# GDN phase: column-tiled token sums, a thin split-weight gate-logit product, and two overlapping head recurrences with deeper small buffers

A Trainium2 kernel in Tile, reviewed for correctness before it was run.

## The reference

~~~python
import math
import jax, jax.numpy as jnp
from jax import lax
import numpy as np
D_MODEL = 1024
BATCH = 1
SEQ = 512
DEPTH = 2
N_A_LAYERS = DEPTH // 2
N_B_LAYERS = DEPTH - N_A_LAYERS
GDN_HEADS = 8
GDN_DK = 128
GDN_DV = 128
GDN_QK_WIDTH = GDN_HEADS * GDN_DK
GDN_V_WIDTH = GDN_HEADS * GDN_DV
GDN_CONV = 4
GDN_CHUNK = 64
GDN_IN_WIDTH = 2 * GDN_QK_WIDTH + 2 * GDN_V_WIDTH + 2 * GDN_HEADS
FOX_HEADS = 16
FOX_HD = 64
FOX_WIDTH = FOX_HEADS * FOX_HD
FOX_QBLOCK = 128
KV_WIDTH = 2 * FOX_WIDTH + FOX_HEADS
D_FF = int(math.ceil(8 * D_MODEL / 3 / 256) * 256)
RMS_EPS = 1e-6
kernel_name = "yoco_gdn_fox_hybrid"
def rms_norm(x, w):
    xf = x.astype(jnp.float32)
    y = xf * lax.rsqrt(jnp.mean(xf * xf, axis=-1, keepdims=True) + RMS_EPS)
    return (y * w.astype(jnp.float32)).astype(x.dtype)
def l2_normalize(x):
    xf = x.astype(jnp.float32)
    return xf * lax.rsqrt(jnp.sum(xf * xf, axis=-1, keepdims=True) + RMS_EPS)
def causal_depthwise_conv_silu(x, w):
    k_width = w.shape[0]
    y = lax.conv_general_dilated(
        x, w[:, None, :].astype(x.dtype), window_strides=(1,), padding=[(k_width - 1, 0)],
        dimension_numbers=("NWC", "WIO", "NWC"), feature_group_count=x.shape[-1])
    return jax.nn.silu(y)
def gated_delta_rule_chunked(q, k, v, g, beta):
    b_sz, t_len, n_h, d_k = q.shape
    d_v = v.shape[-1]
    c = GDN_CHUNK
    n_c = t_len // c
    def to_chunks(a):
        return a.reshape(b_sz, n_c, c, n_h, *a.shape[3:]).swapaxes(2, 3)
    qc, kc, vc, gc, bc = map(to_chunks, (q, k, v, g, beta))
    G = jnp.cumsum(gc, axis=-1)
    causal = jnp.tril(jnp.ones((c, c), dtype=bool))
    strict = jnp.tril(jnp.ones((c, c), dtype=bool), -1)
    diff = G[..., :, None] - G[..., None, :]
    decay_mat = jnp.where(causal, jnp.exp(jnp.where(causal, diff, 0.0)), 0.0)
    kk = jnp.einsum("bnhcd,bnhsd->bnhcs", kc, kc)
    a_strict = jnp.where(strict, bc[..., :, None] * kk * decay_mat, 0.0)
    rhs = jnp.concatenate([bc[..., None] * kc * jnp.exp(G)[..., None], bc[..., None] * vc], axis=-1)
    sol = lax.linalg.triangular_solve(a_strict, rhs, left_side=True, lower=True, unit_diagonal=True)
    w_c, u_c = sol[..., :d_k], sol[..., d_k:]
    a_qk = jnp.einsum("bnhcd,bnhsd->bnhcs", qc, kc) * decay_mat
    g_last = G[..., -1]
    q_dec = qc * jnp.exp(G)[..., None]
    k_dec = kc * jnp.exp(g_last[..., None] - G)[..., None]
    xs = tuple(jnp.moveaxis(a, 1, 0) for a in (q_dec, k_dec, u_c, w_c, a_qk, jnp.exp(g_last)))
    def step(state, inp):
        qg, kd, u_i, w_i, a_i, gl = inp
        v_new = u_i - jnp.einsum("bhcd,bhde->bhce", w_i, state)
        o = jnp.einsum("bhcd,bhde->bhce", qg, state) + jnp.einsum("bhcs,bhse->bhce", a_i, v_new)
        state = state * gl[..., None, None] + jnp.einsum("bhcd,bhce->bhde", kd, v_new)
        return state, o
    s0 = jnp.zeros((b_sz, n_h, d_k, d_v), jnp.float32)
    _, o = lax.scan(step, s0, xs)
    return o.transpose(1, 0, 3, 2, 4).reshape(b_sz, t_len, n_h, d_v)
def gated_deltanet_mixer(h, w_in, conv_w, a_log, dt_bias, out_norm, w_out):
    b_sz, t_len, _ = h.shape
    proj = h @ w_in
    o1 = 2 * GDN_QK_WIDTH + GDN_V_WIDTH
    o2 = o1 + GDN_V_WIDTH
    qkv = causal_depthwise_conv_silu(proj[..., :o1], conv_w)
    z = proj[..., o1:o2].reshape(b_sz, t_len, GDN_HEADS, GDN_DV)
    b_logit = proj[..., o2:o2 + GDN_HEADS]
    a_in = proj[..., o2 + GDN_HEADS:]
    q = qkv[..., :GDN_QK_WIDTH].reshape(b_sz, t_len, GDN_HEADS, GDN_DK)
    k = qkv[..., GDN_QK_WIDTH:2 * GDN_QK_WIDTH].reshape(b_sz, t_len, GDN_HEADS, GDN_DK)
    v = qkv[..., 2 * GDN_QK_WIDTH:].reshape(b_sz, t_len, GDN_HEADS, GDN_DV).astype(jnp.float32)
    q = l2_normalize(q) * (GDN_DK ** -0.5)
    k = l2_normalize(k)
    beta = jax.nn.sigmoid(b_logit.astype(jnp.float32))
    g = -jnp.exp(a_log.astype(jnp.float32)) * jax.nn.softplus(
        a_in.astype(jnp.float32) + dt_bias.astype(jnp.float32))
    o = gated_delta_rule_chunked(q, k, v, g, beta).astype(h.dtype)
    o = rms_norm(o, out_norm) * jax.nn.silu(z)
    return o.reshape(b_sz, t_len, GDN_V_WIDTH) @ w_out
def shared_kv(x, kv_norm, w_kv, b_forget):
    b_sz, t_len, _ = x.shape
    kvf = rms_norm(x, kv_norm) @ w_kv
    k = kvf[..., :FOX_WIDTH].reshape(b_sz, t_len, FOX_HEADS, FOX_HD).transpose(0, 2, 1, 3)
    v = kvf[..., FOX_WIDTH:2 * FOX_WIDTH].reshape(b_sz, t_len, FOX_HEADS, FOX_HD).transpose(0, 2, 1, 3)
    f_logit = (kvf[..., 2 * FOX_WIDTH:] + b_forget).astype(jnp.float32)
    log_f_cum = jnp.cumsum(jax.nn.log_sigmoid(f_logit), axis=1).transpose(0, 2, 1)
    return k, v, log_f_cum
def forgetting_attention_mixer(h, w_q, w_o, k, v, log_f_cum):
    b_sz, t_len, _ = h.shape
    q = (h @ w_q).reshape(b_sz, t_len, FOX_HEADS, FOX_HD).transpose(0, 2, 1, 3)
    scale = FOX_HD ** -0.5
    outs = []
    for blk in range(t_len // FOX_QBLOCK):
        s0 = blk * FOX_QBLOCK
        e = s0 + FOX_QBLOCK
        s = jnp.einsum("bhqd,bhkd->bhqk", q[:, :, s0:e], k[:, :, :e]).astype(jnp.float32) * scale
        s = s + log_f_cum[:, :, s0:e, None] - log_f_cum[:, :, None, :e]
        mask = (s0 + jnp.arange(FOX_QBLOCK))[:, None] >= jnp.arange(e)[None, :]
        p = jax.nn.softmax(jnp.where(mask, s, -jnp.inf), axis=-1)
        outs.append(jnp.einsum("bhqk,bhkd->bhqd", p.astype(v.dtype), v[:, :, :e]))
    o = jnp.concatenate(outs, axis=2)
    return o.transpose(0, 2, 1, 3).reshape(b_sz, t_len, FOX_WIDTH) @ w_o
def swiglu(h, w_in, w_out):
    gu = h @ w_in
    return (jax.nn.silu(gu[..., :D_FF]) * gu[..., D_FF:]) @ w_out
def setup_inputs(seed: int = 0) -> dict:
    key = jax.random.key(seed)
    ks = jax.random.split(key, 20)
    f32 = jnp.float32
    def w(k, shape, fan_in):
        return jax.random.normal(k, shape, f32) * (fan_in ** -0.5)
    def gain(k, shape):
        return 1.0 + 0.1 * jax.random.normal(k, shape, f32)
    x = jax.random.normal(ks[0], (BATCH, SEQ, D_MODEL), f32)
    a_init = jax.random.uniform(ks[9], (N_A_LAYERS, GDN_HEADS), f32, 1.0, 16.0)
    dt = jnp.exp(jax.random.uniform(ks[10], (N_A_LAYERS, GDN_HEADS), f32, math.log(1e-3), math.log(0.1)))
    return {
        "x": x,
        "pre_mix_norm": gain(ks[1], (DEPTH, D_MODEL)),
        "post_mix_norm": gain(ks[2], (DEPTH, D_MODEL)),
        "pre_ffn_norm": gain(ks[3], (DEPTH, D_MODEL)),
        "post_ffn_norm": gain(ks[4], (DEPTH, D_MODEL)),
        "w_ffn_in": w(ks[5], (DEPTH, D_MODEL, 2 * D_FF), D_MODEL),
        "w_ffn_out": w(ks[6], (DEPTH, D_FF, D_MODEL), D_FF),
        "gdn_w_in": w(ks[7], (N_A_LAYERS, D_MODEL, GDN_IN_WIDTH), D_MODEL),
        "gdn_conv": w(ks[8], (N_A_LAYERS, GDN_CONV, 2 * GDN_QK_WIDTH + GDN_V_WIDTH), GDN_CONV),
        "gdn_a_log": jnp.log(a_init),
        "gdn_dt_bias": dt + jnp.log(-jnp.expm1(-dt)),
        "gdn_out_norm": gain(ks[11], (N_A_LAYERS, GDN_DV)),
        "gdn_w_out": w(ks[12], (N_A_LAYERS, GDN_V_WIDTH, D_MODEL), GDN_V_WIDTH),
        "kv_norm": gain(ks[13], (D_MODEL,)),
        "w_kv": w(ks[14], (D_MODEL, KV_WIDTH), D_MODEL),
        "b_forget": 2.0 + 0.5 * jax.random.normal(ks[15], (FOX_HEADS,), f32),
        "fox_w_q": w(ks[16], (N_B_LAYERS, D_MODEL, FOX_WIDTH), D_MODEL),
        "fox_w_o": w(ks[17], (N_B_LAYERS, FOX_WIDTH, D_MODEL), FOX_WIDTH),
    }
def reference(x, pre_mix_norm, post_mix_norm, pre_ffn_norm, post_ffn_norm, w_ffn_in, w_ffn_out,
              gdn_w_in, gdn_conv, gdn_a_log, gdn_dt_bias, gdn_out_norm, gdn_w_out,
              kv_norm, w_kv, b_forget, fox_w_q, fox_w_o):
    k_sh = v_sh = c_sh = None
    for layer in range(DEPTH):
        h = rms_norm(x, pre_mix_norm[layer])
        if layer < N_A_LAYERS:
            i = layer
            mix = gated_deltanet_mixer(h, gdn_w_in[i], gdn_conv[i], gdn_a_log[i], gdn_dt_bias[i],
                                       gdn_out_norm[i], gdn_w_out[i])
        else:
            i = layer - N_A_LAYERS
            if i == 0:
                k_sh, v_sh, c_sh = shared_kv(x, kv_norm, w_kv, b_forget)
            mix = forgetting_attention_mixer(h, fox_w_q[i], fox_w_o[i], k_sh, v_sh, c_sh)
        x = x + rms_norm(mix, post_mix_norm[layer])
        f = swiglu(rms_norm(x, pre_ffn_norm[layer]), w_ffn_in[layer], w_ffn_out[layer])
        x = x + rms_norm(f, post_ffn_norm[layer])
    return x
_drawn_inputs = setup_inputs
def setup_inputs(seed=0):
    import zlib
    import numpy as np
    out = dict(_drawn_inputs(seed))
    spreads = {}
    factors = {}
    for name, (base, spread) in spreads.items():
        noise = np.random.default_rng([zlib.crc32(name.encode()), seed]).standard_normal(out[name].shape)
        drawn = base * np.exp(spread * noise) if base else spread * noise
        out[name] = __import__('jax').numpy.asarray(drawn.astype(out[name].dtype))
    for name, factor in factors.items():
        out[name] = (out[name] * factor).astype(out[name].dtype)
    return out
~~~

## The kernel before

This version passed the check below.

Parts that the change does not touch are left out, as marked.

~~~python
from contextlib import ExitStack
import numpy as np
import concourse.bass as bass
import concourse.tile as tile
from concourse import mybir
from concourse._compat import with_exitstack
from concourse.tensor_handle import DRamTensorHandle, PSumTensorHandle, SBTensorHandle
F32 = mybir.dt.float32
F32R = mybir.dt.float32r
BF16 = mybir.dt.bfloat16
AF = mybir.ActivationFunctionType
ALU = mybir.AluOpType
AX = mybir.AxisListType
P = 128
T = 512
D = 1024
KT = D // P
NC = T // P
GH = 8
FH = 16
DFF = 2816
FT = DFF // P
EPS = 1e-6
NEG = -1e30
ORDERED = {mybir.EngineType.PE, mybir.EngineType.DVE, mybir.EngineType.Activation, mybir.EngineType.Pool,
           mybir.EngineType.SP}
SLACK = 0.1
NEVER = 1e9
class Tile:
    def __init__(self, tag, index, pool, shape, dt, name, kw):
# ... lines 31 to 35 left out
        self.make = lambda: pool.tile(shape, dt, name=name, **kw)
# ... lines 37 to 40 left out
class View:
# ... lines 42 to 54 left out
    def cells(self):
        (row, n), *dims = self.proto.ap
        key = (self.proto.offset, self.proto.ap, self.proto.dtype)
        if key not in CELLS:
            b = 2 if self.proto.dtype == BF16 else 4
            at = np.zeros(1, int) + self.proto.offset % row
            for step, count in dims:
                at = (at[:, None] + step * np.arange(count)[None]).reshape(-1)
            cols = np.unique(at * b // 128)
            p0 = self.proto.offset // row
            CELLS[key] = [(q, int(c)) for q in range(p0 // 32, (p0 + n - 1) // 32 + 1) for c in cols]
        return CELLS[key]
CELLS = {}
# ... lines 68 to 85 left out
class Plan:
# ... lines 87 to 142 left out
            name = ap.tensor.name
            d = self.written.get(name, {})
            t = max([t, self.base.get(name, 0.0)] + [d.get(i, 0.0) for i in self.parts(ap)])
        return t
    def cost(self, eng, op, out, ins, kw):
        n = 1
        for d in out.shape[1:]:
            n *= d
        psum = any(bass.MemoryType.PSUM in str(a.space) for a in ins)
        if eng == "SP" or op == "dma_start":
            return n * 4 * out.shape[0] / 380e3, 2.0 if eng == "SP" else 5.0
        if eng == "PE":
            w = ins[0]
            rows, cols = w.shape[0], out.shape[0]
            if w.dtype == F32R:
                t = max(0.109, n / 2400 + 0.0135)
            elif w.dtype == BF16:
                t = n / 2400 + 0.01
            elif op == "transpose":
                t = 0.109
            elif rows <= 32:
                t = 0.026
            elif rows <= 64:
                t = 0.117
            elif cols == 64:
                t = 0.112 * n / P
            else:
                t = 2 * max(0.111, n / 1200)
            self.grid = (w.dtype == F32R, rows <= 32, rows <= 64, cols <= 64)
            return t, 0.2
        if eng == "ACT":
            m = 1
            for d in ins[0].shape[1:]:
                m *= d
            t = (m + (172 if psum else 224)) / 1200
            if not isinstance(kw.get("scale", 1.0), float):
                t += 0.09
            if kw.get("accum_out") is not None:
                t += 0.19
            return t, 0.06
        if eng == "POOL":
            if op == "memset":
                return 0.1 + n / 960, 0.06
            return (0.5 + n * 0.13 if kw.get("op") == ALU.pow else 0.1 + n * 2.28e-3), 0.06
        if op == "tensor_reduce":
            n = 1
            for d in ins[0].shape[1:]:
                n *= d
        if op == "transpose":
            return n * 2.05e-3, 0.06
        fast = op in ("tensor_copy", "tensor_scalar", "memset") and not psum
        t = (n / (2 if fast else 1) + (207 if op == "scalar_tensor_tensor" else 155)) / 960
        if op == "tensor_scalar" and n > 32:
# ... lines 196 to 239 left out
def groups_of(items):
    groups = []
    tables = [None, [], []]
    for it in items:
# ... lines 244 to 255 left out
        for views, writes in ((it.ins, False), (it.outs, True)):
            for v in views:
# ... lines 258 to 260 left out
                if t.first is None:
# ... lines 262 to 265 left out
                    if t.last and t.last.first:
                        after(t.last.first, -9.0)
                elif t.first is not g:
                    after(t.first, -9.0)
                if not t.uses or t.uses[-1] is not g:
                    t.uses.append(g)
                for c in v.cells():
                    cell = t.cells.setdefault(c, [None, []])
                    if cell[0] and not (writes and it.on == "PE" == cell[0].on):
                        after(cell[0], cell[0].late)
                    elif cell[0]:
                        after(cell[0], 0.0)
                    if writes:
# ... lines 279 to 355 left out
ROUNDS = 4
STAY = 0.0
LOG = []
@with_exitstack
def trunk(
# ... lines 361 to 366 left out
    heads: bass.AP,
    w_small: bass.AP,
    w_gdn: bass.AP,
    w_gdn_out: bass.AP,
# ... lines 371 to 379 left out
):
    nc = tc.nc
    plan = Plan()
    PE, DVE, ACT, POOL, SP = (
# ... lines 384 to 386 left out
    def pool(name, bufs=1, **kw):
        return ctx.enter_context(tc.tile_pool(name=name, bufs=bufs, **kw))
# ... lines 389 to 393 left out
    kpool = pool("work")
    spool = pool("small")
    psum = pool("psum", space=bass.MemoryType.PSUM)
    dram = pool("dram", space=bass.MemoryType.DRAM)
# ... lines 398 to 401 left out
    def t2(tag, bufs, dt=F32, p=None):
        return plan.tile(tag, bufs, (p or kpool), [P, T], dt, nm(tag))
# ... lines 404 to 407 left out
    def h_pair(dt=F32R):
        return plan.tile("h", 8, hpool, [P, 2, T], dt, nm("h"))
    def b_pair(dt=F32R):
        return plan.tile("b", 23, bpool, [P, 2, T], dt, nm("b"))
    def small(shape, tag, bufs, dt=F32):
        return plan.tile(tag, bufs, spool, shape, dt, nm(tag))
    def bank(tag, bufs):
        return plan.tile(tag, bufs, psum, [P, T], F32, nm(tag))
# ... lines 416 to 427 left out
    cst_sb = plan.tile(None, 1, const, [P, 2, P], F32, "cst_sb")
# ... lines 429 to 431 left out
    gains_sb = plan.tile(None, 1, const, [P, gains.shape[1]], F32, "gains_sb")
    heads_sb = plan.tile(None, 1, const, [P, 32], F32, "heads_sb")
    conv_sb = plan.tile(None, 1, const, [P, 24, 4], F32, "conv_sb")
    def gain(i, kt):
        return gains_sb[:, i * KT + kt : i * KT + kt + 1]
    PRE_MIX, POST_MIX, PRE_FFN, POST_FFN, KVN = 0, 2, 4, 6, 8
    onorm = gains_sb[:, 9 * KT : 9 * KT + 1]
    identb = plan.tile(None, 1, const, [P, P], BF16, "identb")
    negb = plan.tile(None, 1, const, [P, P], BF16, "negb")
    negq = plan.tile(None, 1, const, [P, P], BF16, "negq")
    SLR = plan.tile(None, 1, const, [P, P], F32R, "SLR")
    ones = plan.tile(None, 1, const, [P, P], F32, "ones")
    mhalf = plan.tile(None, 1, const, [P, NC], F32, "mhalf")
    phalf = plan.tile(None, 1, const, [P, NC], F32, "phalf")
    junk0 = plan.tile(None, 1, const, [P, 1], F32, "junk0")
# ... lines 447 to 453 left out
    def resume(e):
        t = e[2]
        for w in e[4]:
            if callable(w):
                t = max(t, w())
            elif isinstance(w, float):
                t = max(t, w)
            elif w == "done":
                t = max(t, e[5] + SLACK)
            elif w[0] == "#":
                t = max(t, plan.slot(w[1:]))
            else:
# ... lines 466 to 499 left out
    def land(pieces=1):
        i = len(landed)
        src, n, _, cols, _, _ = seq[i]
        t = plan.tile("wf", 4, wpool, [P, KT, P], F32, nm("wf"))
        landed.append(t)
        step = n // pieces
        return [lambda k=k: SP.dma_start(out=t[:, k : k + step, :cols], in_=src[:, k : k + step])
                for k in range(0, n, step)]
    def halve(pieces=1, act=ACT, dve=None):
        i = len(ready)
        _, n, eng, cols, thin, ahead = seq[i]
        t = landed[i]
        if ahead:
            hi, lo = (b_pair().rearrange("p a (b c) -> p (a b) c", c=P) for _ in range(2))
        else:
            hi = plan.tile("wh", 4, wpool, [P, KT, P], F32R, nm("wh"))
# ... lines 516 to 518 left out
        elif not thin:
            lo = plan.tile("wl", 4, wpool, [P, KT, P], F32R, nm("wl"))
            ready.append((hi[:, :, :cols], lo[:, :, :cols]))
        else:
            lo = hi[:, :, cols:]
            ready.append(hi[:, :, : 2 * cols])
        landed[i] = None
        left[i] = n * T
        index[hi.tensor.name] = i
        step = n // pieces
        def piece(k):
            a, h, l = (w[:, k : k + step, :cols] for w in (t, hi, lo))
            act.activation(h, a, AF.Copy)
            (dve or eng).tensor_tensor(out=l, in0=a, in1=f(h), op=ALU.subtract)
# ... lines 533 to 539 left out
    def next_halves():
        i = len(ready)
        landing()
        late = plan.free["DVE"] - plan.now()
        slow = late > 4.0 and used[0] < i and "n0.rs0" in signals
        for go in halve(dve=POOL if slow else DVE):
            go()
        landing()
        signal(f"half{i}")
    def halver():
        while len(ready) < len(seq):
            i = len(ready)
            if seq[i][5]:
                yield ("#b",)
            elif len(ring) > 3:
                yield (f"left{ring[-4]}",)
            yield (lambda: 0.0 if used[0] >= i else min(plan.free["DVE"], plan.free["POOL"]) - 0.4,)
# ... lines 557 to 572 left out
    MM = 0.216
    def product(ps, w, k, xp, first, last, tok=slice(0, T)):
        hi, lo = w
        PE.matmul(ps, lhsT=hi[:, k], rhs=xp[:, 0, tok], start=first, stop=False)
        PE.matmul(ps, lhsT=lo[:, k], rhs=xp[:, 0, tok], start=False, stop=False)
        PE.matmul(ps, lhsT=hi[:, k], rhs=xp[:, 1, tok], start=False, stop=last)
        spent(hi, tok.stop - tok.start)
    def thin_product(ps, w, k, xp):
        for i in range(2):
            PE.matmul(ps[0:32], lhsT=w[:, k], rhs=xp[:, i], start=k == 0 and i == 0, stop=k == KT - 1 and i == 1)
        spent(w, T)
    def products(ps, w, h, n=KT, first=True, last=True, tok=slice(0, T)):
        for k in range(n):
            yield (max(plan.base[ps.tensor.name], plan.ready(w[0][:, k], w[1][:, k], h[k][:, 0, tok], h[k][:, 1, tok])),)
            product(ps, w, k, h[k], first and k == 0, last and k == n - 1, tok)
    def split(pair, src):
        ACT.activation(pair[:, 0], src, AF.Copy)
        DVE.tensor_tensor(out=pair[:, 1], in0=src, in1=f(pair[:, 0]), op=ALU.subtract)
    HALF = (slice(0, T // 2), slice(T // 2, T))
    def accumulate(acc, src, k, tok, act=ACT, dve=DVE):
        sq = w_tile() if k else acc
        act.activation(sq[:, tok], src, AF.Square)
        if k:
            dve.tensor_tensor(out=acc[:, tok], in0=acc[:, tok], in1=sq[:, tok], op=ALU.add)
    def token_sums(ps, src, chunks):
        for c in chunks:
            PE.matmul(ps[:, c : c + 1], lhsT=src[:, ck(c)], rhs=ones[:, 0:1], start=True, stop=True)
    def token_rsqrt(acc, tok, r, use):
        cs = range(tok.start // P, tok.stop // P)
        sl = slice(cs[0], cs[-1] + 1)
        yield ("#sm", plan.ready(acc[:, tok]))
        ps = sm()
        token_sums(ps, acc, cs)
        m = small([P, NC], "tokr", 4)
        DVE.tensor_scalar(out=m[:, sl], in0=ps[:, sl], scalar1=1.0 / D, scalar2=EPS, op0=ALU.mult, op1=ALU.add)
        POOL.tensor_tensor(out=r[:, sl], in0=m[:, sl], in1=mhalf[:, sl], op=ALU.pow)
        yield ("done", "#mid")
        ps = mid()
        for c in cs:
            PE.transpose(ps[:, ck(c)], r[:, c : c + 1].broadcast_to([P, P]), ident)
        use(ps[:, tok])
    def halves_of(x, k, sets, hs, tok, act=ACT, dve=DVE):
        for (g, _), h in zip(sets, hs):
            hi, lo, src = h[k][:, 0, tok], h[k][:, 1, tok], x[k][:, tok]
            act.activation(hi, src, AF.Copy, scale=gain(g, k))
            dve.scalar_tensor_tensor(out=lo, in0=src, scalar=gain(g, k), in1=f(hi), op0=ALU.mult, op1=ALU.subtract)
    class Norm:
        def __init__(self, name, sets):
            self.name, self.sets = name, sets
            self.h = [[alloc() for _ in range(KT)] for _, alloc in sets]
            self.acc, self.rs, self.r = w_tile(), w_tile(), small([P, NC], "tokn", 2)
        def factor(self, i, tok):
            def use(ps):
# ... lines 626 to 628 left out
    def boundary(i, x, mix, acc, g, norm):
        tok = HALF[i]
        r = small([P, NC], "tokp", 2)
        banks = []
        yield from token_rsqrt(acc, tok, r, banks.append)
# ... lines 634 to 664 left out
    def out_products(ops, g, wait, x, norm_of, mix=None):
# ... lines 666 to 679 left out
        if wait:
            early = 3
            ws, pss = [], []
            for _ in range(early):
                yield ("#prj",)
                ws.append(unit())
                pss.append(prj())
                yield from products(pss[-1], ws[-1], ops, KT - 1, True, False)
            yield wait
            for o, (w, ps) in enumerate(zip(ws, pss)):
                product(ps, w, KT - 1, ops[KT - 1], False, True)
                evac(o, ps, full)
                yield ()
        for o in range(early, KT - TAIL):
# ... lines 694 to 697 left out
            evac(o, ps, full)
        ws = [unit() for _ in range(TAIL)]
        for i, tok in enumerate(HALF):
            for j, w in enumerate(ws):
                yield ("#prj",)
                ps = prj()
# ... lines 704 to 709 left out
    TAIL = 3
    AHEAD = 3
    def add(w, eng, n=KT, cols=P, thin=False, ahead=False):
        seq.append((w, n, eng, cols, thin, ahead))
    def out_units(w, k0, nk, eng, tail=True):
        def one(o, e=None):
# ... lines 716 to 722 left out
    def first_units(norm):
        ws = []
        yield ("#ob",)
        pss = [obank()]
# ... lines 727 to 729 left out
        for i, tok in enumerate(HALF):
            for group in ((0, 1), (2,)):
                for k in range(KT):
                    yield (f"{norm.name}.h{i}.{k}",)
                    for j in group:
                        if len(ws) <= j:
                            ws.append(unit())
                        product(pss[j][:, tok], ws[j], k, norm.h[0][k], k == 0, k == KT - 1, tok)
        return set_aside(pss)
    def set_aside(pss):
# ... lines 740 to 743 left out
        return raw
    def softplus_parts(dst, src, tmp, act=ACT, dve=DVE):
        relu, e, z, z2 = (tmp() for _ in range(4))
        dve.tensor_scalar(out=relu, in0=src, scalar1=0.0, scalar2=None, op0=ALU.max)
        dve.scalar_tensor_tensor(out=e, in0=relu, scalar=-2.0, in1=src, op0=ALU.mult, op1=ALU.add)
        act.activation(e, e, AF.Exp)
        dve.tensor_scalar(out=z, in0=e, scalar1=2.0, scalar2=None, op0=ALU.add)
# ... lines 751 to 755 left out
            dve.scalar_tensor_tensor(out=e, in0=e, scalar=1.0 / n, in1=z2, op0=ALU.add, op1=ALU.mult)
        dve.scalar_tensor_tensor(out=e, in0=e, scalar=1.0, in1=z, op0=ALU.add, op1=ALU.mult)
        dve.scalar_tensor_tensor(out=dst, in0=e, scalar=2.0, in1=relu, op0=ALU.mult, op1=ALU.add)
    def token_logits(ps, norm, dst, n=2):
        rows = w_tile()
        m = n * 16
        DVE.tensor_tensor(out=rows[0:m], in0=ps[0:m], in1=norm.rs[0:m], op=ALU.mult)
        yield ("done", "#sm")
        ps = sm()
        for c in range(NC):
            PE.transpose(ps[:, ck(c, m)], rows[0:m, ck(c)], ident[0:m, 0:m])
        part = ps[:, 0 : NC * m].rearrange("p (c i h) -> p c i h", i=n, h=16)
        DVE.tensor_copy(dst, part[:, :, 0])
        if n == 2:
            DVE.tensor_tensor(out=dst, in0=part[:, :, 1], in1=dst, op=ALU.add)
    def sc(name, dt=F32):
        return plan.tile(None, 1, const, [P, NC, GH], dt, name)
    beta, g, eG, eGn, egl, w_t, u_t, q_t = (sc(n) for n in ("beta", "g", "eG", "eGn", "egl", "w_t", "u_t", "q_t"))
    ghl = plan.tile(None, 1, const, [P, 2, NC, GH], F32R, "ghl")
    EG, KA, og = [], [], [None] * GH
    diag = []
    def blocks():
        return b_pair(F32).rearrange("p a (b c) -> p (a b) c", c=32)
    def gates(ps, n0):
        yield ("n0.rs0",)
        ba = small([P, NC, 16], "ba", 1)
        yield from token_logits(ps, n0, ba, 1)
        ealog = small([P, GH], "ealog", 1)
        ACT.activation(ealog, heads_sb[:, 0:8], AF.Exp)
        ta = small([P, NC, GH], "sp", 5)
        DVE.tensor_tensor(
            out=ta, in0=ba[:, :, 8:16], in1=heads_sb[:, 8:16].unsqueeze(1).broadcast_to([P, NC, GH]), op=ALU.add
        )
        softplus_parts(g, ta, lambda: small([P, NC, GH], "sp", 5), ACT, DVE)
        DVE.scalar_tensor_tensor(
            out=g, in0=g, scalar=-1.0, in1=ealog.unsqueeze(1).broadcast_to([P, NC, GH]), op0=ALU.mult, op1=ALU.mult
        )
        DVE.tensor_copy(ghl[:, 0], g)
        DVE.tensor_tensor(out=ghl[:, 1], in0=g, in1=f(ghl[:, 0]), op=ALU.subtract)
        ACT.activation(beta, ba[:, :, 0:8], AF.Exp, scale=-1.0)
        DVE.tensor_scalar(out=beta, in0=beta, scalar1=1.0, scalar2=None, op0=ALU.add)
        DVE.reciprocal(out=beta, in_=beta)
        signal("g")
        yield ("done", "#sm")
        gflat = g.rearrange("p c h -> p (c h)")
        ps = sm()
        PE.matmul(ps[:, 0:32], lhsT=U, rhs=gflat, start=True, stop=True)
        PE.matmul(ps[:, 32:64], lhsT=ones, rhs=gflat, start=True, stop=True)
        ACT.activation(eG.rearrange("p c h -> p (c h)"), ps[:, 0:32], AF.Exp)
        DVE.tensor_scalar(out=eGn, in0=eG, scalar1=-1.0, scalar2=None, op0=ALU.mult)
        ACT.activation(egl.rearrange("p c h -> p (c h)"), ps[:, 32:64], AF.Exp)
        Ub = U.unsqueeze(1).unsqueeze(1).broadcast_to([P, 2, NC, P])
        def steps(hd):
# ... lines 809 to 842 left out
    def k_post(hd, ps, rs):
        kT = KA[hd // 2][0][:, hd % 2]
        AT = KA[hd // 2][1][:, hd % 2]
        yield ("n0.rs0",) if rs is not None else (calm(),)
        yield from conv_taps(ps, rs, 8 + hd, kT)
        yield ("E",)
# ... lines 849 to 854 left out
        token_sums(ps2, sq, range(NC))
        se = small([P, NC], "se", 2)
        DVE.tensor_scalar(out=se, in0=ps2[:, 0:NC], scalar1=EPS, scalar2=None, op0=ALU.add)
        POOL.tensor_tensor(out=u_t[:, :, hd], in0=se, in1=phalf, op=ALU.pow)
# ... lines 859 to 867 left out
        for b in range(4):
            rows = slice(b * 32, b * 32 + 32)
            src = AT[rows].rearrange("p (c t) -> p c t", t=P)[:, :, b * 32 : b * 32 + 32]
            dst = diag[0][rows, hd * 4 : hd * 4 + 4]
            if b % 2:
                DVE.tensor_copy(dst, src)
            else:
                ACT.activation(dst, src, AF.Copy)
        signal(f"A{hd}")
    def inverse():
# ... lines 878 to 884 left out
        for s in range(31):
            n, m = 31 - s, s + 1
            pr = small([P, 256], "pr", 1)[:, : n * m].rearrange("p (n m) -> p n m", m=m)
            DVE.tensor_tensor(
                out=pr, in0=A_l[:, s, s + 1 :].unsqueeze(2).broadcast_to([P, n, m]),
# ... lines 890 to 907 left out
    def merge(q, Td):
# ... lines 909 to 919 left out
        X = w_tile().rearrange("p (g s) -> p g s", s=64)
# ... lines 921 to 941 left out
        X = w_tile().rearrange("p (g s) -> p g s", s=64)
# ... lines 943 to 949 left out
    Q, V, Z = {}, {}, []
# ... lines 951 to 974 left out
        yield (calm(), "#a")
        vT = a_tile()
        yield from conv_taps(ps, rs, 16 + hd, vT)
        ACT.activation(vT, vT, AF.Silu)
        yield ("done", "#mid")
        ps = mid()
        for c in range(NC):
            PE.transpose(ps[:, ck(c)], vT[:, ck(c)], ident)
        vu = w_tile()
        for c in range(NC):
            ACT.activation(vu[:, ck(c)], ps[:, ck(c)], AF.Copy, scale=u_t[:, c, hd : hd + 1])
        V[hd] = vu
        signal(f"v{hd}", 2.0)
    def z_post(hd, ps, rs):
        if hd % 2 == 0:
            Z.append(b_pair(F32))
        zs = Z[hd // 2][:, hd % 2]
        if rs is not None:
            DVE.tensor_tensor(out=zs, in0=ps, in1=rs, op=ALU.mult)
            plan.hold(ps, False)
        yield ("E",)
        ACT.activation(zs, ps if rs is None else zs, AF.Silu)
        plan.hold(ps, False)
        signal(f"z{hd}", 2.0)
    def recurrence(hd):
        kT, AT, E = KA[hd // 2][0][:, hd % 2], KA[hd // 2][1][:, hd % 2], EG[hd // 2][:, hd % 2]
        yield (f"T{hd // 2}", f"q{hd}", f"v{hd}") + ((f"s{hd - 1}",) if hd else ()) + ("#mid",)
        qT, PT = Q[hd]
        vu = V[hd]
        ps = mid()
        for c in range(NC - 1):
            PE.transpose(ps[:, ck(c)], kT[:, ck(c)], ident)
        kd = w_tile()
        for c in range(NC - 1):
            DVE.tensor_scalar(
                out=kd[:, ck(c)], in0=ps[:, ck(c)], scalar1=E[:, c * P + P - 1 : c * P + P], scalar2=None, op0=ALU.mult
            )
        ms = small([P, NC], "ms", 2)
        junk = small([P, P], "junk", 1)
        o = w_tile()
        S = None
        for c in range(NC):
            rhs = vu[:, ck(c)]
            if S is not None:
                yield (plan.ready(S), "#sm", "#ob")
                ps = sm()
                PE.matmul(ps[:, :P], lhsT=kT[:, ck(c)], rhs=S, start=True, stop=True)
                rhs = small([P, P], "rhs", 2)
                DVE.scalar_tensor_tensor(
                    out=rhs, in0=ps[:, :P], scalar=eGn[:, c, hd : hd + 1], in1=vu[:, ck(c)], op0=ALU.mult, op1=ALU.add
                )
                ps = obank()
                PE.matmul(ps[:, :P], lhsT=qT[:, ck(c)], rhs=S, start=True, stop=True)
                ACT.activation(o[:, ck(c)], ps[:, :P], AF.Copy, scale=eG[:, c, hd : hd + 1])
            yield (plan.ready(rhs), "#sm")
            ps = sm()
            PE.matmul(ps[:, :P], lhsT=AT[:, ck(c)], rhs=rhs, start=True, stop=True)
            y = small([P, P], "y", 2)
            ACT.activation(y, ps[:, :P], AF.Copy, scale=w_t[:, c, hd : hd + 1])
            yield (plan.ready(y), "#sm", "#ob")
            if c < NC - 1:
                ps = sm()
                PE.matmul(ps[:, :P], lhsT=kd[:, ck(c)], rhs=y, start=True, stop=True)
                S2 = small([P, P], "S", 3)
                if S is None:
                    DVE.tensor_copy(S2, ps[:, :P])
                else:
                    DVE.scalar_tensor_tensor(
                        out=S2, in0=S, scalar=egl[:, c, hd : hd + 1], in1=ps[:, :P], op0=ALU.mult, op1=ALU.add
                    )
            ps = obank()
            PE.matmul(ps[:, :P], lhsT=PT[:, ck(c)], rhs=y, start=True, stop=True)
            if S is None:
                DVE.tensor_copy(o[:, ck(c)], ps[:, :P])
            else:
                DVE.tensor_tensor(out=o[:, ck(c)], in0=ps[:, :P], in1=o[:, ck(c)], op=ALU.add)
            ACT.activation(junk, o[:, ck(c)], AF.Square, accum_out=ms[:, c : c + 1])
            S = S2
        signal(f"s{hd}")
        DVE.scalar_tensor_tensor(
            out=ms, in0=ms, scalar=1.0 / P, in1=q_t[:, :, hd], op0=ALU.mult, op1=ALU.add
        )
        fo = small([P, NC], "fo", 2)
        POOL.tensor_tensor(out=fo, in0=ms, in1=mhalf, op=ALU.pow)
        for c in range(NC):
            DVE.tensor_scalar(out=o[:, ck(c)], in0=o[:, ck(c)], scalar1=fo[:, c : c + 1], scalar2=None, op0=ALU.mult)
        signal(f"o{hd}", 0.0)
        yield (f"z{hd}", "done", "#mid")
        ps = mid()
        for c in range(NC):
# ... lines 1065 to 1129 left out
    def last_products(ops, x):
# ... lines 1131 to 1133 left out
        mix = [h_pair(F32) for _ in range(NC // 2)]
        mean = small([P, NC], "mean", 1)
        spawn(turned(x, xt), -1)
        def sums(c, ps):
            t = small([P, 1], "ss", 4)
            ACT.activation(w_tile(), ps, AF.Square, accum_out=t)
            return t
# ... lines 1141 to 1145 left out
        def second_half(c, ps):
            m = w_tile()
            t = sums(c, ps)
            DVE.tensor_tensor(out=m, in0=ps, in1=row[:, 1], op=ALU.mult)
            r = small([P, 1], "rr", 4)
            DVE.scalar_tensor_tensor(out=r, in0=t, scalar=1.0 / D, in1=mean[:, c : c + 1], op0=ALU.mult, op1=ALU.add)
            POOL.tensor_tensor(out=r, in0=r, in1=mhalf[:, 0:1], op=ALU.pow)
# ... lines 1153 to 1156 left out
        for i, use in enumerate((first_half, second_half)):
# ... lines 1158 to 1165 left out
            for us in [[u] for u in range(FT // 2 - 3)] + [list(range(FT // 2 - 3, FT // 2))]:
                ws = [unit() for _ in us]
                for c in range(NC):
                    for u, w in zip(us, ws):
                        for j in range(2):
                            hi, lo = (v.rearrange("p (a b) c -> p a (b c)", a=2)[:, j] for v in w)
# ... lines 1172 to 1179 left out
    spf = plan.tile(None, 1, const, [P, NC, FH], F32, "spf")
# ... lines 1181 to 1183 left out
    def forget(ps, norm):
        fl = small([P, NC, FH], "fl", 2)
        yield from token_logits(ps, norm, fl)
        DVE.scalar_tensor_tensor(
            out=fl, in0=fl, scalar=-1.0, in1=heads_sb[:, 16:32].unsqueeze(1).broadcast_to([P, NC, FH]),
            op0=ALU.mult, op1=ALU.subtract,
        )
        softplus_parts(spf, fl, lambda: small([P, NC, FH], "sp2", 4))
        yield ("done", "#sm")
        ps = sm()
        PE.matmul(ps[:, : NC * FH], lhsT=U, rhs=spf.rearrange("p c h -> p (c h)"), start=True, stop=False)
        for c in range(NC - 1):
            PE.matmul(ps[:, (c + 1) * FH : NC * FH], lhsT=ones, rhs=spf[:, c : c + 1].broadcast_to([P, NC - 1 - c, FH]),
                      start=False, stop=c == NC - 2)
        ncum = small([P, NC, FH], "fl", 2)
        DVE.tensor_copy(ncum.rearrange("p c h -> p (c h)"), ps[:, : NC * FH])
        yield ("done", "#mid")
# ... lines 1201 to 1205 left out
        crow[0] = plan.tile(None, 1, dram, [FH, 2, T], F32, "crow")
        SP.dma_start(out=crow[0], in_=f(rows[0:FH]))
        signal("crow")
    HEAD = (slice(0, 64), slice(64, 128))
# ... lines 1210 to 1220 left out
    QZ, KL = [], []
# ... lines 1222 to 1244 left out
    def values_main(half, h, r):
        pairs = [h_pair(F32) for _ in range(2)]
        V2[half] = [pairs[c // 2][:, c % 2] for c in range(NC)]
        ws = []
        for c in range(NC):
            yield ("#prj",)
            ps = prj()
            for k in range(KT):
                if c == 0 and k % 2 == 0:
                    ws.append(unit())
                w = [x.rearrange("p (a b) c -> p a (b c)", a=2)[:, k % 2] for x in ws[k // 2]]
                yield (plan.ready(*w),)
                for n, (m, x) in enumerate(((w[0], 0), (w[1], 0), (w[0], 1))):
# ... lines 1258 to 1265 left out
    def attention(pr):
# ... lines 1267 to 1272 left out
        for i in reversed(range(NC)):
            n = (i + 1) * P
            pp = b_pair(F32)
            m = small([P, 8], "m", 4)
            pss = []
            for j in range(2):
# ... lines 1279 to 1308 left out
        yield ("done",)
        for b in range(i + 1):
            for j in range(2):
                PE.matmul(o_ps[0][64 * j : 64 * j + 64, ck(i)], lhsT=vt[b][:, v0 + 64 * j : v0 + 64 * j + 64],
                          rhs=pT[:, j, ck(b)], start=b == 0, stop=b == i)
        signal(f"av{pr}.{i}")
        if i == 0:
            op = b_pair()
            split(op, o_ps[0])
            oT[pr] = op
            signal(f"av{pr}", 1.2)
            signal(f"oT{pr}", 2.0)
    phase = [0]
    def eng():
        phase[0] += 1
        return POOL if phase[0] % 3 == 0 else DVE
    def eng_mix():
        phase[0] += 1
        return DVE if phase[0] % 3 == 0 else POOL
    GDN_ORDER = [("k", i) for i in range(5)] + [("z", 0), ("k", 5), ("z", 1), ("k", 6), ("z", 2), ("k", 7)]
    GDN_ORDER += [("z", i) for i in range(3, GH)]
    for hd in range(GH):
        GDN_ORDER += [("q", hd), ("v", hd)]
    for kind, hd in GDN_ORDER:
        add(w_gdn["qkvz".index(kind) * GH + hd], DVE)
        if (kind, hd) == ("k", 0):
            add(w_small[0], DVE, cols=16)
    out_units(w_gdn_out, 0, KT, eng)
    def ffn_units(layer):
        if layer:
            for j in range(2 * FT):
                add(w_ffn_in[layer, j], DVE, ahead=j < AHEAD)
            for u in range(FT):
                add(w_down[u], DVE)
            return
        for i in range(2):
            for j in range(2 * F1 * i, 2 * (FT if i else F1)):
                add(w_ffn_in[layer, j], DVE if j < 4 else eng(), ahead=j < AHEAD)
            out_units(w_ffn_out[layer], F1 * i, FT - F1 if i else F1, eng, i == 1)
    ffn_units(0)
    for pr in range(FH // 2):
        add(w_q[pr], DVE if pr < 6 else eng_mix(), ahead=pr < AHEAD)
    add(w_small[1], DVE, cols=16, thin=True)
    for half in range(2):
        for pr in range(4 * half, 4 * half + 4):
            add(w_k[pr], eng_mix())
            if pr % 4 == 0:
                for u in range(4):
                    add(w_v[4 * half + u], eng_mix())
    out_units(w_o, 0, KT, eng)
    ffn_units(1)
    def main():
        ACT.dma_start(out=gains_sb, in_=gains)
# ... lines 1362 to 1371 left out
        ACT.dma_start(out=conv_sb, in_=conv)
        DVE.memset(ones, 1.0)
        DVE.memset(mhalf, -0.5)
        DVE.memset(phalf, 0.5)
        ACT.activation(junk0, phalf[:, 0:1], AF.Exp)
        warm = mid()
        for _ in range(11):
            PE.matmul(warm[:, 0:P], lhsT=ones, rhs=ones, start=True, stop=True)
        plan.drop(warm)
        n0 = Norm("n0", [(PRE_MIX, b_pair)])
        hs = [h_pair() for _ in range(KT)]
        full = slice(0, T)
        first, logits = halve(2, ACT, DVE), halve(1, ACT, DVE)
        for k in range(KT + 2):
            if k < KT:
                halves_of(x0, k, n0.sets, n0.h, full, ACT, DVE)
            if k < 2:
                first[k]()
            else:
                accumulate(n0.acc, x0[k - 2], k - 2, full, ACT, DVE)
            if k == 2:
                logits[0]()
# ... lines 1394 to 1397 left out
        def first_factor():
            yield from n0.factor(0, full)
        spawn(halver(), 5)
        def scaled_halves():
            yield ("n0.rs0",)
            t = []
            for k in range(KT + 1):
                yield (calm(0.8),)
                if k < KT:
                    t.append(w_tile())
                    DVE.scalar_tensor_tensor(
                        out=t[k], in0=x0[k], scalar=gain(PRE_MIX, k), in1=n0.rs, op0=ALU.mult, op1=ALU.mult)
                    plan.hold(x0[k], False)
                    ACT.activation(hs[k][:, 0], t[k], AF.Copy)
                if k > 0:
                    DVE.tensor_tensor(out=hs[k - 1][:, 1], in0=t[k - 1], in1=f(hs[k - 1][:, 0]), op=ALU.subtract)
            signal("n0.s")
        def operand():
            return (hs, None) if signals.get("n0.s", NEVER) <= plan.now() + 1.0 else (n0.h[0], n0.rs)
        spawn(first_factor(), -4)
        spawn(scaled_halves(), -2.8)
        diag.append(blocks())
        h = n0.h[0]
        spawn(inverse(), -2.5)
        for kind, hd in GDN_ORDER:
            if kind == "k" and hd % 2 == 0:
                KA.append((b_pair(F32), b_pair(F32)))
            if kind in "qv" and hd >= 3:
                yield (f"s{hd - 3}",)
            yield ("#prj",)
            ps = prj()
            op, rs = operand()
            if (kind, hd) == ("k", 0):
                yield ("#prj",)
                ws, pb = [unit(), unit()], prj()
                for k in range(KT):
                    product(ps, ws[0], k, h[k], k == 0, k == KT - 1)
                    product(pb[:16], ws[1], k, h[k], k == 0, k == KT - 1)
                    yield (plan.ready(h[min(k + 1, KT - 1)][:, 1]),)
                spawn(gates(pb, n0), -3)
            else:
                yield from products(ps, unit(), op)
            plan.hold(ps)
            spawn(dict(q=q_post, k=k_post, v=v_post, z=z_post)[kind](hd, ps, rs), -2)
            if kind == "v":
                spawn(recurrence(hd), -3)
        x = []
        def reload():
            for k in range(KT):
                t = a_tile()
                ACT.dma_start(out=t, in_=xT[:, k])
                x.append(t)
        yield tuple(f"og{i}" for i in range(GH - 1))
        def get_x():
            if not x:
                reload()
            return x
        n1 = yield from out_products(
            og, POST_MIX, (f"og{GH - 1}",), get_x, lambda: Norm("n1", [(PRE_FFN, h_pair)])
        )
        n2 = yield from ffn_main(x, 0, n1, lambda: Norm("n2", [(PRE_MIX + 1, h_pair), (KVN, b_pair)]))
        qs = yield from first_units(n2)
        while len(qs) < FH // 2:
            pss = []
# ... lines 1462 to 1476 left out
        for k in range(KT):
            thin_product(ps, w, k, n2.h[1][k])
            yield ()
        spawn(forget(ps, n2), -3)
# ... lines 1481 to 1499 left out
def layout(x, pre_mix_norm, post_mix_norm, pre_ffn_norm, post_ffn_norm, w_ffn_in, w_ffn_out, gdn_w_in, gdn_conv,
           gdn_a_log, gdn_dt_bias, gdn_out_norm, gdn_w_out, kv_norm, w_kv, b_forget, fox_w_q, fox_w_o):
    c = np.ascontiguousarray
    def cols(w):
        k, m = w.shape
        return c(w.reshape(k // P, P, m // P, P).transpose(2, 1, 0, 3))
# ... lines 1506 to 1512 left out
    cst = np.stack([s == t, s <= t, s > t, np.where(s > t, NEG, 0.0), np.where(s < t, NEG, 0.0)]).astype(np.float32).transpose(1, 0, 2)
    small = np.stack([gdn_w_in[0][:, 4 * D :], w_kv[:, 2 * D :]])
    ffn_in = []
    for w in w_ffn_in:
        b = cols(w)
        ffn_in.append(np.stack([b[:FT], b[FT:]], 1).reshape(2 * FT, P, KT, P))
    return {
# ... lines 1520 to 1523 left out
        "heads": c(np.concatenate([rep(gdn_a_log[0]), rep(gdn_dt_bias[0]), rep(b_forget)], 1)),
        "w_small": c(small.reshape(2, KT, P, 16).transpose(0, 2, 1, 3)),
        "w_gdn": cols(gdn_w_in[0][:, : 4 * D]),
        "w_gdn_out": cols(gdn_w_out[0]),
        "w_ffn_in": c(np.stack(ffn_in)),
        "w_ffn_out": c(np.stack([cols(w) for w in w_ffn_out[:1]])),
        "w_down": c(w_ffn_out[1].reshape(FT // 2, 2, P, 2, 4, P).transpose(3, 0, 2, 1, 4, 5).reshape(FT, P, KT, P)),
        "gain_row": c(rep(post_ffn_norm[1]).reshape(P, 2, T)),
        "w_k": cols(w_kv[:, :D]),
        "w_v": c(w_kv[:, D : 2 * D].reshape(4, 2, P, 2, 4, P).transpose(3, 0, 2, 1, 4, 5).reshape(KT, P, KT, P)),
        "w_q": cols(fox_w_q[0]),
        "w_o": cols(fox_w_o[0]),
    }
def program(arrays):
    import concourse.bacc as bacc
    nc = bacc.Bacc("TRN2", target_bir_lowering=False, num_devices=1, dynamic_dma_scratch_size=2048)
    args = [
        nc.dram_tensor(f"in_{n}_dram", a.shape, mybir.dt.from_np(a.dtype), kind="ExternalInput").ap()
        for n, a in arrays.items()
    ]
    args.append(nc.dram_tensor("out_0_dram", (P, NC, D), F32, kind="ExternalOutput").ap())
# ... lines 1545 to 1555 left out
~~~

## The change

The change shortens PE time and latency in the gated-delta part of the trunk. Token sums are cut into four 32-column stationary tiles per chunk, so each one-column reduction is cheap, and the cost model learns that price. The beta/decay logits use the packed hi|lo thin weight already used for the forget gate: two matmuls per k-tile instead of three, with the halves added after the transpose. A head's recurrence may now start once the head two before it has finished, so two serial chains interleave, and the tiles they share get more slots.

~~~diff
--- before.py
+++ after.py
@@ -165,8 +165,10 @@
             elif rows <= 64:
                 t = 0.117
             elif cols == 64:
                 t = 0.112 * n / P
+            elif cols == 32:
+                t = 0.03
             else:
                 t = 2 * max(0.111, n / 1200)
             self.grid = (w.dtype == F32R, rows <= 32, rows <= 64, cols <= 64)
             return t, 0.2
@@ -595,9 +597,11 @@
         if k:
             dve.tensor_tensor(out=acc[:, tok], in0=acc[:, tok], in1=sq[:, tok], op=ALU.add)
     def token_sums(ps, src, chunks):
         for c in chunks:
-            PE.matmul(ps[:, c : c + 1], lhsT=src[:, ck(c)], rhs=ones[:, 0:1], start=True, stop=True)
+            for b in range(4):
+                PE.matmul(ps[ck(b, 32), c : c + 1], lhsT=src[:, c * P + b * 32 : c * P + b * 32 + 32],
+                          rhs=ones[:, 0:1], start=True, stop=True)
     def token_rsqrt(acc, tok, r, use):
         cs = range(tok.start // P, tok.stop // P)
         sl = slice(cs[0], cs[-1] + 1)
         yield ("#sm", plan.ready(acc[:, tok]))
@@ -778,9 +782,9 @@
         return b_pair(F32).rearrange("p a (b c) -> p (a b) c", c=32)
     def gates(ps, n0):
         yield ("n0.rs0",)
         ba = small([P, NC, 16], "ba", 1)
-        yield from token_logits(ps, n0, ba, 1)
+        yield from token_logits(ps, n0, ba)
         ealog = small([P, GH], "ealog", 1)
         ACT.activation(ealog, heads_sb[:, 0:8], AF.Exp)
         ta = small([P, NC, GH], "sp", 5)
         DVE.tensor_tensor(
@@ -997,9 +1001,9 @@
         plan.hold(ps, False)
         signal(f"z{hd}", 2.0)
     def recurrence(hd):
         kT, AT, E = KA[hd // 2][0][:, hd % 2], KA[hd // 2][1][:, hd % 2], EG[hd // 2][:, hd % 2]
-        yield (f"T{hd // 2}", f"q{hd}", f"v{hd}") + ((f"s{hd - 1}",) if hd else ()) + ("#mid",)
+        yield (f"T{hd // 2}", f"q{hd}", f"v{hd}") + ((f"s{hd - 2}",) if hd > 1 else ()) + ("#mid",)
         qT, PT = Q[hd]
         vu = V[hd]
         ps = mid()
         for c in range(NC - 1):
@@ -1008,19 +1012,19 @@
         for c in range(NC - 1):
             DVE.tensor_scalar(
                 out=kd[:, ck(c)], in0=ps[:, ck(c)], scalar1=E[:, c * P + P - 1 : c * P + P], scalar2=None, op0=ALU.mult
             )
-        ms = small([P, NC], "ms", 2)
-        junk = small([P, P], "junk", 1)
+        ms = small([P, NC], "ms", 3)
+        junk = small([P, P], "junk", 2)
         o = w_tile()
         S = None
         for c in range(NC):
             rhs = vu[:, ck(c)]
             if S is not None:
                 yield (plan.ready(S), "#sm", "#ob")
                 ps = sm()
                 PE.matmul(ps[:, :P], lhsT=kT[:, ck(c)], rhs=S, start=True, stop=True)
-                rhs = small([P, P], "rhs", 2)
+                rhs = small([P, P], "rhs", 3)
                 DVE.scalar_tensor_tensor(
                     out=rhs, in0=ps[:, :P], scalar=eGn[:, c, hd : hd + 1], in1=vu[:, ck(c)], op0=ALU.mult, op1=ALU.add
                 )
                 ps = obank()
@@ -1028,15 +1032,15 @@
                 ACT.activation(o[:, ck(c)], ps[:, :P], AF.Copy, scale=eG[:, c, hd : hd + 1])
             yield (plan.ready(rhs), "#sm")
             ps = sm()
             PE.matmul(ps[:, :P], lhsT=AT[:, ck(c)], rhs=rhs, start=True, stop=True)
-            y = small([P, P], "y", 2)
+            y = small([P, P], "y", 3)
             ACT.activation(y, ps[:, :P], AF.Copy, scale=w_t[:, c, hd : hd + 1])
             yield (plan.ready(y), "#sm", "#ob")
             if c < NC - 1:
                 ps = sm()
                 PE.matmul(ps[:, :P], lhsT=kd[:, ck(c)], rhs=y, start=True, stop=True)
-                S2 = small([P, P], "S", 3)
+                S2 = small([P, P], "S", 5)
                 if S is None:
                     DVE.tensor_copy(S2, ps[:, :P])
                 else:
                     DVE.scalar_tensor_tensor(
@@ -1331,9 +1335,9 @@
         GDN_ORDER += [("q", hd), ("v", hd)]
     for kind, hd in GDN_ORDER:
         add(w_gdn["qkvz".index(kind) * GH + hd], DVE)
         if (kind, hd) == ("k", 0):
-            add(w_small[0], DVE, cols=16)
+            add(w_small[0], DVE, cols=16, thin=True)
     out_units(w_gdn_out, 0, KT, eng)
     def ffn_units(layer):
         if layer:
             for j in range(2 * FT):
@@ -1431,9 +1435,9 @@
                 yield ("#prj",)
                 ws, pb = [unit(), unit()], prj()
                 for k in range(KT):
                     product(ps, ws[0], k, h[k], k == 0, k == KT - 1)
-                    product(pb[:16], ws[1], k, h[k], k == 0, k == KT - 1)
+                    thin_product(pb, ws[1], k, h[k])
                     yield (plan.ready(h[min(k + 1, KT - 1)][:, 1]),)
                 spawn(gates(pb, n0), -3)
             else:
                 yield from products(ps, unit(), op)
~~~

## The check

The check is the build for the chip, then a run in the instruction-level simulator with its race detector on. The run must end, and the outputs must be finite and agree with the reference within bounds. The ways it can end:

A. it passes
B. a data race: two accesses to the same memory (SBUF, PSUM or DRAM) that nothing orders, a PSUM bank conflict among them
C. a semaphore race: a wait that different increments can meet, or an increment or clear that is not ordered with a wait and can change what the wait sees
D. deadlock or hang: instructions wait on each other for ever, whether the build finds the cycle, the simulator stops, or the run times out
E. NaN or inf turns up in an output or on the way
F. wrong values: finite, but they differ from the reference by more than the check allows
G. a read of memory that was never written or still holds another tile's data, or an access out of bounds
H. the build refuses the kernel: no space, an operand or instruction that the hardware rules do not allow, or a check of the builder such as low-precision accumulation
I. the chip stops the program with an error

## The review, before the run

The excerpt hides the scheduler's slot handling, the `w_tile` count and the body of `merge`. Those are the limits of this reading.

**Recurrence overlap, who can be live.** `recurrence(hd)` now waits on `s{hd-2}`. It also waits on `q{hd}`, whose projection is held by `yield (f"s{hd - 3}",)`. A running head hd therefore implies that hd-2 and hd-3 have finished, so at most two chains are open. Head hd+3 cannot pass a lagging hd, because its q projection needs `s{hd}`.

**Small tiles.**
- `S`: a chain holds its old state until the new one is written, so it holds at most 2 tiles. Two chains hold 4, against 5 slots. If one chain stalls on a state while the other writes all three of its states, the stalled chain's next tile is the fifth.
- `rhs` and `y`: each is written before one yield and consumed after it. Two are live at most, against 3 slots.
- `ms`: lives from the start of the head to the `fo` pow, which is issued in the same resume as `signal(f"s{hd}")`. Two are live, against 3 slots.
- `junk`: its last write precedes that signal. Two are live, against 2 slots.
- `fo`: written and consumed without a yield between. Its 2 slots still suffice.

**PSUM in the recurrence.** Every `sm()` and `obank()` tile is written and evacuated inside one resume, after a yield on `"#sm"` or `"#ob"`. Interleaving two chains never leaves a half-used bank across a yield. Each matmul there is `start=True, stop=True`, so no accumulation group is left open.

**Large tiles.** Each open chain also owns `kd` and `o` from `w_tile()`, beside its `vu`. The second chain adds two more 2 KiB tiles, and the `w` count was not raised. If the count were exact before, first writes of `kd` or `o` could wait on slots whose release sits behind them on an in-order engine. The count is not visible. The norm and projection phases also keep several `w` tiles open, which suggests some room.

**SBUF space.** `junk` +512 B, `rhs` +512 B, `y` +512 B, `S` +1024 B and a small `ms` add about 2.5 KiB per partition. The visible big tags are 23 `b` and 8 `h` pairs plus 12 weight tiles at 4 KiB, or 172 KiB. `dynamic_dma_scratch_size=2048` shows that space was already being recovered. This is tight, and it cannot be closed from the text.

**Token sums.** `ck(b, 32)` gives partitions 0, 32, 64 and 96. The stationary slice `src[:, c * P + b * 32 : ...]` carries the matching 32 tokens, so row t of column c is the same sum as before. All 128 partitions are written before `ps[:, sl]` or `ps2[:, 0:NC]` is read. The Trainium skill's TensorE page allows column tiles at 0/32/64/96. Its PSUM page limits a first matmul's clear to the bank and quadrants written, so the four tiles do not disturb each other. Operands are plain F32. Attention already writes column tiles at `64 * j`. Matmul output bases of 32 and 96 are the forms not shown elsewhere in the excerpt.

**Thin logits.** With `thin=True`, `halve` writes hi into columns 0–15 and lo into 16–31 of one `wh` tile, and `unit()` returns 32 columns. `thin_product` fills `ps[0:32]`, with start on k=0, i=0 and stop on k=7, i=1. `spent(w, T)` runs 8 times for `left = 8 * T`, so the counter reaches zero.

`token_logits` with its default n=2 scales 32 rows by `norm.rs[0:32]`, transposes and adds the halves. The final add has one PSUM and one SBUF input. This path already serves `forget`. The lo·lo term is now included, so accuracy does not fall.

**Cost model.** The `cols == 32` branch changes planned times and not operands. F32R and narrow-row matmuls are caught by earlier branches.

**Races.** Tile derives the waits from accesses, and no manual semaphore is added.

The least trusted place is the unchanged `w_tile` budget under two open recurrences, followed by total SBUF space.

Chances: A 66%, B 3%, C 1%, D 12%, E 1%, F 4%, G 2%, H 10%, I 1%.

Forecast: A

## The result

The version passed the check. It also gave the right result on a Trainium2 chip.

## An earlier try

An earlier version of this change deadlocked:

~~~text
DeadlockException: Deadlock detected!
Tile wf_409_2007 (needed by I-2008, InstDMACopy from kernel.py::76) is waiting for a slot of tag 'wf' of pool 'weights' (bufs=4); all of that tag's slots are held by wf_259_1633, wf_273_1841, wf_368_1853, wf_393_1923.
Tile junk_309_1958 (needed by I-1960, InstActivation from kernel.py::76) is waiting for a slot of tag 'junk' of pool 'small' (bufs=1); all of that tag's slots are held by junk_302_1930.
Tile ob_334_1988 (needed by I-1989, InstMatmult from kernel.py::76) is waiting for a slot of tag 'ob' of pool 'psum' (bufs=1); all of that tag's slots are held by ob_329_1974.
If the tiles on a line above must be live at the same time, raise bufs= for their tag or give some of them another tag.
  line 1555, in kernel: nc = program(arrays)
  line 1549, in program: with tile.TileContext(nc) as tc:
~~~

From that version to this one:

~~~diff
--- before.py
+++ after.py
@@ -1008,19 +1008,19 @@
         ps = mid()
         for c in range(NC - 1):
             PE.transpose(ps[:, ck(c)], kT[:, ck(c)], ident)
         kd = w_tile()
         for c in range(NC - 1):
             DVE.tensor_scalar(
                 out=kd[:, ck(c)], in0=ps[:, ck(c)], scalar1=E[:, c * P + P - 1 : c * P + P], scalar2=None, op0=ALU.mult
             )
         ms = small([P, NC], "ms", 3)
-        junk = small([P, P], "junk", 1)
+        junk = small([P, P], "junk", 2)
         o = w_tile()
         S = None
         for c in range(NC):
             rhs = vu[:, ck(c)]
             if S is not None:
                 yield (plan.ready(S), "#sm", "#ob")
                 ps = sm()
                 PE.matmul(ps[:, :P], lhsT=kT[:, ck(c)], rhs=S, start=True, stop=True)
                 rhs = small([P, P], "rhs", 3)
~~~

## Which parts matter

Each of these was run through the same check:

- the change without its part at lines 169 to 169 (from `else:`) of the kernel before: passed the check
- the change without its part at lines 599 to 782 (from `PE.matmul(ps[:, c : c + 1], lhsT=src[:, ck(c)], rhs=ones[:, 0:1], star`) of the kernel before: passed the check
- the change without its part at lines 1001 to 1013 (from `yield (f"T{hd // 2}", f"q{hd}", f"v{hd}") + ((f"s{hd - 1}",) if hd els`) of the kernel before: passed the check

## Why

**The scratch tile decides.** `junk` is created once per head. It is written on ACT in every chunk by `ACT.activation(junk, o[:, ck(c)], AF.Square, accum_out=ms[:, c : c + 1])`, so it stays live from a head's first chunk to its last. The head wait is now `s{hd - 2}`, the q and v projections still wait on `s{hd - 3}`, so no head passes a lagging one two or more heads before it, and `signal(f"s{hd}")` comes after the last of those writes. A third head's `junk` therefore comes after the last use of the first one, which leaves at most two open tiles. The passing version has exactly two slots: `junk = small([P, P], "junk", 2)`.

**The earlier try had one slot and deadlocked.** In code order, an older head first writes its `junk` and yields. The younger head then reaches its own first Square, and the older head's remaining Squares come later.

With one slot, the younger Square waits for the older tile's release. That release needs the older head's later Squares, which sit behind the waiter on in-order ACT. The message names `junk_309_1958`, needed by the activation I-1960, as waiter and `junk_302_1930` as holder. That the holder still had uses behind I-1960 is inferred from its being held.

The `ob` and `wf` lines fit as consequences. Some `ob` banks are emptied by ACT, and weight pieces pass through `act.activation(h, a, AF.Copy)`. The printed diff between the two versions is only `junk` from 1 to 2, and that ended the deadlock.

**Overlap and slot count belong together.** The run without lines 1001 to 1013 restores `s{hd - 1}`, `ms` at 2 and `junk` at 1, and it passed. One slot is enough for serial heads. One slot under the overlap deadlocked, and two under the overlap passed.

**PSUM under two chains.** The message gives `ob` one slot. Each `obank()` in the recurrence is written by its matmul and emptied in the same resume, for example by `ACT.activation(o[:, ck(c)], ps[:, :P], AF.Copy, scale=eG[:, c, hd : hd + 1])`. No chain keeps that bank across a yield, so one bank serves both. Keeping it across a yield could create the same kind of knot as `junk` (not run).

**Other tiles.** `ms`, `rhs`, `y` and `S` already stood at 3, 3, 3 and 5 in the earlier try. Whether their old counts would do under the overlap was not run. The pass shows that the `w` tiles and the SBUF space sufficed, but not by what margin.

**Token sums.** `ps[ck(b, 32), c : c + 1]` starts at partitions 0, 32, 64 and 96. The stationary slice `c * P + b * 32` carries the same 32 tokens, so each sum lands on its own token. The Trainium skill's TensorE page allows output tiles at those starts. A wrong offset would put sums on other tokens (not run).

**Thin logits.** `thin_product` writes 32 rows: hi products in 0 to 15 and lo products in 16 to 31. `token_logits` with n=2 adds the two. The run without lines 599 to 782 restores the old token sums and the argument `1` in `gates`. If the other thin lines stayed, as the range says, that run dropped the weight's low half from the gate logits and still passed. The check therefore does not prove the low-half addition; the code does.

**Cost branch.** The version without `elif cols == 32` passed, so that branch is not needed to pass the check.

**Not settled.** How the hidden ordering rounds fix each engine's sequence, and whether a different plan would exceed two open heads, is not shown.

## On a chip

This version also gave the right result on a Trainium2 chip, so the four column-tiled sums and the overlapped heads are confirmed there for the inputs used. A simulator pass alone would have left open how real timing and the column tiles on the PE array behave, though the TensorE skill page supports output starts at 0, 32, 64 and 96. Nothing shown says whether the version is faster.

## The review in hindsight

The forecast was right. The step that decided it was the live count tied to the signal: "at most two chains are open", then "its last write precedes that signal. Two are live, against 2 slots". That is the number the earlier try got wrong, and the review derived it from the order of the last Square and `signal(f"s{hd}")`.

The weak point is the ranking. The review put the least trust in the `w_tile` budget and SBUF space, and gave `junk` one line among five. `junk` is the only small tile whose new count equals the derived live count with none spare among those the change raised. It is held across every yield between a head's first and last Square and written on in-order ACT. That combination marks it as a place where one slot fewer can close a cycle, and the visible code showed it.

The statement that the lo·lo term is included holds by `thin_product`, which multiplies both weight halves by both operand halves.

## What to carry to other kernels

When a wait is loosened so that two trips of a serial chain overlap, recount every tile a trip creates, scratch outputs that nobody reads included. A tile created once per trip and written in every step is held from its first write to its last. With one slot and an engine whose instruction order the kernel fixes (`tc.manual_schedule`), the second trip's first write can block the first trip's remaining writes: here one slot deadlocked and two passed. A pass with a precision term apparently left out shows that the check need not prove that term, so trace it in the code.
